# A change to a kernel

A Trainium2 kernel in raw Bass. Each change is traced through the code before it is run; then its result is given, and at the end why.

## The inputs

From the reference program:

~~~python
D_MODEL = 1024
BATCH = 1
SEQ = 256
DEPTH = 2
N_Q_HEADS = 16
N_KV_HEADS = 2
HEAD_DIM = 64
WINDOW = 128
ATT_BLOCK = 128
GLA_HEADS = 4
GLA_DK = 128
GLA_DV = 256
GLA_RANK = 16
GLA_GATE_NORMALIZER = 16.0
GLA_CHUNK = 16
D_FF = 2816
N_MOD = 9
EPS = 1e-6
ATT_Q_W = N_Q_HEADS * HEAD_DIM
ATT_KV_W = N_KV_HEADS * HEAD_DIM
GLA_K_W = GLA_HEADS * GLA_DK
GLA_V_W = GLA_HEADS * GLA_DV
IN_SPLIT_SIZES = (ATT_Q_W, ATT_KV_W, ATT_KV_W, GLA_K_W, GLA_K_W, GLA_V_W, GLA_RANK, GLA_V_W, D_MODEL, D_MODEL)
IN_COLS = ATT_Q_W + 2 * ATT_KV_W + 2 * GLA_K_W + 2 * GLA_V_W + GLA_RANK + 2 * D_MODEL
kernel_name = 'hybrid_swa_gla_macaron_adaln'
_drawn_inputs = setup_inputs
def setup_inputs(seed: int = 0) -> dict:
    key = jax.random.key(seed)
    ks = jax.random.split(key, 20)
    def w(k, shape, fan_in, gain=1.0):
        return jax.random.normal(k, shape, jnp.float32) * (gain * fan_in ** -0.5)
    def norm_gain(k, shape):
        return 1.0 + 0.02 * jax.random.normal(k, shape, jnp.float32)
    L = DEPTH
    return {
        'x': jax.random.normal(ks[0], (BATCH, SEQ, D_MODEL), jnp.float32),
        'c': jax.random.normal(ks[1], (BATCH, D_MODEL), jnp.float32),
        'ada_w': w(ks[2], (L, D_MODEL, N_MOD * D_MODEL), D_MODEL, 0.5),
        'ada_b': 0.02 * jax.random.normal(ks[3], (L, N_MOD * D_MODEL), jnp.float32),
        'norm1': norm_gain(ks[4], (L, D_MODEL)),
        'ffn1_w_in': w(ks[5], (L, D_MODEL, 2 * D_FF), D_MODEL),
        'ffn1_w_out': w(ks[6], (L, D_FF, D_MODEL), D_FF),
        'norm_mix': norm_gain(ks[7], (L, D_MODEL)),
        'mix_w_in': w(ks[8], (L, D_MODEL, IN_COLS), D_MODEL),
        'attn_sinks': jax.random.normal(ks[9], (L, N_Q_HEADS), jnp.float32),
        'gla_w_gate': w(ks[10], (L, GLA_RANK, GLA_K_W), GLA_RANK),
        'gla_b_gate': 0.1 * jax.random.normal(ks[11], (L, GLA_K_W), jnp.float32),
        'gla_out_norm': norm_gain(ks[12], (L, GLA_DV)),
        'mix_w_out': w(ks[13], (L, D_MODEL, D_MODEL), D_MODEL),
        'norm2': norm_gain(ks[14], (L, D_MODEL)),
        'ffn2_w_in': w(ks[15], (L, D_MODEL, 2 * D_FF), D_MODEL),
        'ffn2_w_out': w(ks[16], (L, D_FF, D_MODEL), D_FF),
        'final_norm': norm_gain(ks[17], (D_MODEL,)),
    }
def setup_inputs(seed=0):
    import zlib
    import numpy as np
    out = dict(_drawn_inputs(seed))
    spreads = {}
    factors = {'norm1': 8.0,
     'norm_mix': 8.0,
     'attn_sinks': 64.0,
     'gla_b_gate': 7.801,
     'gla_out_norm': 8.0,
     'norm2': 8.0,
     'final_norm': 8.115}
    for name, (base, spread) in spreads.items():
        noise = np.random.default_rng([zlib.crc32(name.encode()), seed]).standard_normal(out[name].shape)
        drawn = base * np.exp(spread * noise) if base else spread * noise
        out[name] = __import__('jax').numpy.asarray(drawn.astype(out[name].dtype))
    for name, factor in factors.items():
        out[name] = (out[name] * factor).astype(out[name].dtype)
    return out
~~~

## The kernel

This version passes the check below. Parts that the changes do not touch are left out, as marked.

~~~python
from contextlib import ExitStack
import concourse.bass as bass
from concourse import mybir
F32 = mybir.dt.float32
F32R = mybir.dt.float32r
I32 = mybir.dt.int32
ALU = mybir.AluOpType
ACT = mybir.ActivationFunctionType
AX_X = mybir.AxisListType.X
P = 128
L = 2
D = 1024
KD = D // P
SEQ = 256
T = SEQ // P
D_FF = 2816
FC = 256
NJ = D_FF // FC
HEADS, DH, GROUP = 16, 64, 8
GH, DK, DV, RANK = 4, 128, 256, 16
CH = 16
NC = P // CH
EPS = 1e-6
MASKED = -1e30
RSQRT_SEED = float(0x5F3759DF)
UNIT = 2048
KA = 4
QKV0 = RANK + 2 * 128
N_CHUNK = 13
MIX_UNITS = 2 * N_CHUNK + KD // 2
NS = 3
MQ = MIX_UNITS // NS
FFN_UNITS = (NJ, NJ, NJ - 1)
NSEQ = [2 * n + MQ for n in FFN_UNITS]
ADA_W = 3 * D
C_VB0, C_LKV, C_Q, C_VB1, C_KB, C_QB, C_R, C_GB, C_GA = 0, 1, 2, 4, 5, 6, 7, 9, 11
TRANSPOSED = (C_KB, C_QB, C_Q, C_Q + 1)
HEAD_ORDER = [0, 1, 2, 3, 8, 9, 10, 11, 4, 5, 6, 7, 12, 13, 14, 15]
ADA_AT = ((0, 0), (2, 2), (4, 4), (6, 7), (9, 9), (11, 12), (14, 15), (17, 18))
SPLIT_FIRST = (5, 11, 21, 22)
def mix_plan():
    steps = {
        4: [("gate_z",)], 5: [("gate_log",)], 11: [("gate_exp",), ("ks_diff", 0)], 12: [("k_turn",), ("ks_mul", 0)],
        13: [("q_exp",), ("state",)], 18: [("lin_rms", 0)],
        22: [("lin_norm", 0), ("lin_rms", 1), ("lin_norm", 1)],
    }
    for r in range(4):
        for at, what in ((14, "a"), (15, "o")):
# ... lines 49 to 56 left out
    split_lo = {u: [("split_lo", u + NS - 1)] for u in range(22)}
    split_lo[22] = [("split_lo", 24), ("split_lo", 25)]
# ... lines 59 to 83 left out
PLAN = mix_plan()
class Signal:
    def __init__(self, sem, per_layer, before=0, by=1):
        self.sem, self.per_layer, self.before, self.by = sem, per_layer, before, by
    def at(self, layer, n):
        return layer * (self.per_layer * self.by) + (n + self.before) * self.by
class Chain:
    def __init__(self, engine, sem, per_layer):
        self.engine, self.sem, self.per_layer = engine, sem, per_layer
        self.before, self.start, self.n = 0, 0, 0
    def enter(self, layer):
        self.before = self.n
        self.start, self.n = layer * self.per_layer + self.before, 0
    def leave(self):
        assert self.n == self.per_layer, (self.n, self.per_layer)
        self.start, self.n = L * self.per_layer + self.before, 0
    def link(self, ins):
        self.n += 1
        ins.then_inc(self.sem, 1)
        self.engine.wait_ge(self.sem, self.start + self.n)
NEWTON_THREES = (3.0, 12.0, 768.0)
NEWTON_SCALE = 2.0 ** 26
ACT_CHAIN, DVE_CHAIN = 2, 108
def trunk(nc, x_in, cond_in, stream0, stream1, stream2, w_last, ada_first, ada_w, ada_bias, gains, sinks, gate_w, gate_b,
          gla_gain, final_gain, out):
    w_stream = (stream0, stream1, stream2)
    with ExitStack() as ctx:
        def sb(name, shape, dt=F32):
            return ctx.enter_context(nc.sbuf_tensor(name, shape, dt))
        def signal(name, per_layer, before=0, by=1):
            return Signal(ctx.enter_context(nc.semaphore(name)), per_layer, before, by)
        w_raw = [sb(f"w_raw{s}", [P, UNIT]) for s in range(NS)]
        w_hi = [sb(f"w_hi{s}", [P, UNIT], F32R) for s in range(NS)]
        w_lo = [sb(f"w_lo{s}", [P, UNIT], F32R) for s in range(NS)]
# ... lines 118 to 136 left out
        gla_gain_row = sb("gla_gain_row", [P, DV])
        att_mask = sb("att_mask", [P, 3 * P])
        gla_mask = sb("gla_mask", [P, P])
        with ExitStack() as ffn_ctx:
            silu_g = ffn_ctx.enter_context(nc.sbuf_tensor("silu_g", [P, T, FC], F32))
            hidden = ffn_ctx.enter_context(nc.sbuf_tensor("hidden", [P, T, FC], F32))
            hid_hi = ffn_ctx.enter_context(nc.sbuf_tensor("hid_hi", [P, 2, SEQ], F32R))
            hid_lo = ffn_ctx.enter_context(nc.sbuf_tensor("hid_lo", [P, 2, SEQ], F32R))
            last_raw = ffn_ctx.enter_context(nc.sbuf_tensor("last_raw", [P, UNIT], F32))
            last_hi = ffn_ctx.enter_context(nc.sbuf_tensor("last_hi", [P, UNIT], F32R))
            last_lo = ffn_ctx.enter_context(nc.sbuf_tensor("last_lo", [P, UNIT], F32R))
        with ExitStack() as first_ctx:
            ada_stage = [first_ctx.enter_context(nc.sbuf_tensor(f"ada_stage{k}", [P, 2 * D], F32)) for k in range(KD)]
            diag = [first_ctx.enter_context(nc.sbuf_tensor(f"diag{t}", [P, P], F32)) for t in range(T)]
# ... lines 151 to 156 left out
        w_gates = sb("w_gates", [P, T, D])
# ... lines 158 to 176 left out
        ps = ctx.enter_context(nc.psum_tensor("ps", [P, 8, 512], F32))
        SUMS, HID, Y = 3, 2, 4
        SCORES, TURNED, LIN = 4, 5, 6
        HID_PARTS = NJ + 2
        const_in = signal("const_in", 0, by=16)
        stage_in = [signal(f"stage_in{k}", 0, by=16) for k in range(KD)]
        raw_in = [signal(f"raw_in{s}", NSEQ[s], by=16) for s in range(NS)]
        last_in = signal("last_in", 2, by=16)
        ada_in = signal("ada_in", 3 * KD, by=16)
        seeded = [signal(f"seeded{m}", 3, by=16) for m in range(3)]
        layer_in = signal("layer_in", 4, by=16)
        out_sent = signal("out_sent", 0, by=16)
        made = signal("made", 0)
        acc_cleared = signal("acc_cleared", 3)
        keys_cleared = signal("keys_cleared", 0)
        cond_ready = signal("cond_ready", 0)
        hi_done = [signal(f"hi_done{s}", NSEQ[s]) for s in range(NS)]
        half_hi_done = signal("half_hi_done", 2)
        last_hi_done = signal("last_hi_done", 2)
        squared = signal("squared", 3 * T)
        h_mod_act = signal("h_mod_act", 3 * T)
        h_hi_done = signal("h_hi_done", 3 * T * 2)
        silu_done = signal("silu_done", 2 * NJ * T)
        hid_hi_done = signal("hid_hi_done", 2 * HID_PARTS)
        gate_row_done = signal("gate_row_done", 6)
        act_chain = ctx.enter_context(nc.semaphore("act_chain"))
# ... lines 203 to 228 left out
        dve_chain = ctx.enter_context(nc.semaphore("dve_chain"))
# ... lines 230 to 237 left out
        th_used = signal("th_used", 6)
# ... lines 239 to 261 left out
        FFN1, MIX, FFN2 = range(3)
        q0 = {FFN1: [0, 0, 0], MIX: list(FFN_UNITS), FFN2: [n + MQ for n in FFN_UNITS]}
        ffn_no = {FFN1: 0, FFN2: 1}
        MADE = 9
        CONSTS = 4
        def bank_of(c):
            return 2 * (c % 2)
        def flat(ap):
            return ap.rearrange("p a b -> p (a b)")
        def chunk_done(engine, layer, c):
            u = 2 * c + 1
            engine.wait_ge(used[u % NS].sem, used[u % NS].at(layer, q0[MIX][u % NS] + u // NS + 1))
        def hid_no(f, j, t=1):
            if isinstance(j, int) and j == 0:
                return f * HID_PARTS + 1 + t
            if isinstance(j, int) and j == NJ - 1:
                return f * HID_PARTS + NJ + 1 + t
            return f * HID_PARTS + j + 2
        def hid_bank(j, t):
            return ps[:, 1 if (j, t) == (0, 0) else HID, :].rearrange("p (k i) -> p k i", k=2)[:, :, t * P:(t + 1) * P]
        def half_of(buf, t, half):
            return buf[:, half * KA:(half + 1) * KA, t * P:(t + 1) * P]
        def as_tiles(ap):
            return ap.rearrange("p (k i) -> p k i", i=P)
        block = ctx.enter_context(nc.Block())
        @block.sync
        def _(sp):
            sp.dma_start(cond[:, :], cond_in).then_inc(const_in.sem, 16)
            sp.dma_start(gain_cols[:, :, :], gains).then_inc(const_in.sem, 16)
            sp.dma_start(x[:, :, :], x_in).then_inc(const_in.sem, 16)
            sp.wait_ge(first_cleared.sem, 1)
            sp.dma_start(ada_acc[0:1, 1:3, :], ada_bias[0:1, 1:3, :]).then_inc(const_in.sem, 16)
            for k in range(KD):
                sp.dma_start(ada_stage[k][:, :], ada_first[k]).then_inc(stage_in[k].sem, 16)
            def load(s, layer, q):
                sp.wait_ge(lo_done[s].sem, lo_done[s].at(layer, q))
                sp.dma_start(w_raw[s][:, :], w_stream[s][bass.ds(layer * NSEQ[s] + q, 1)].rearrange("a p n -> p (a n)"))\
                    .then_inc(raw_in[s].sem, 16)
            def load_ada(layer, n):
                sp.wait_ge(ada_used.sem, ada_used.at(layer, n))
                sp.dma_start(ada_raw[:, :], ada_w[bass.ds(layer * (3 * KD) + n, 1)].rearrange("a p n -> p (a n)"))\
                    .then_inc(ada_in.sem, 16)
            def ffn(layer, stage):
                q = q0[stage]
                for s in range(NS):
                    load(s, layer, q[s])
                load(0, layer, q[0] + 1)
                load(1, layer, q[1] + 1)
                load_ada(layer, stage * KD)
                with sp.Fori(1, KD) as j:
                    load(0, layer, q[0] + 1 + j)
                    load(1, layer, q[1] + 1 + j)
                    load(2, layer, q[2] + j)
                    load_ada(layer, stage * KD + j)
                sp.dma_start(last_raw[:, :], w_last[bass.ds(layer * 2 + ffn_no[stage], 1)]
                             .rearrange("a p n -> p (a n)")).then_inc(last_in.sem, 16)
                with sp.Fori(KD, NJ - 1) as j:
                    load(0, layer, q[0] + 1 + j)
                    load(1, layer, q[1] + 1 + j)
                    load(2, layer, q[2] + j)
            with sp.Fori(0, L) as layer:
                ffn(layer, FFN1)
                for dst, src in ((sink_rows, sinks), (gate_weight, gate_w), (gate_bias, gate_b), (gla_gain_row, gla_gain)):
                    sp.dma_start(dst[:, :], src[bass.ds(layer, 1)].rearrange("a p n -> p (a n)"))\
                        .then_inc(layer_in.sem, 16)
                for u in range(2 * NS - 1):
                    load(u % NS, layer, q0[MIX][u % NS] + u // NS)
                load_ada(layer, MIX * KD)
                for what, *arg in PLAN:
                    if what == "split_lo" and arg[0] + NS < MIX_UNITS:
                        u = arg[0] + NS
                        load(u % NS, layer, q0[MIX][u % NS] + u // NS)
                    elif what == "ada" and 2 in arg[1] and arg[0] + 1 < KD:
                        load_ada(layer, MIX * KD + arg[0] + 1)
                ffn(layer, FFN2)
            for s in (0, 1):
                load(s, L, 0)
            sp.wait_ge(ada_used.sem, ada_used.at(L, 0))
            sp.dma_start(ada_raw[:, 0:D], final_gain).then_inc(const_in.sem, 16)
            for t in range(T):
                sp.wait_ge(final_done.sem, t + 1)
                sp.dma_start(out[t * P:(t + 1) * P, :], xn[:, t, :]).then_inc(out_sent.sem, 16)
            sp.wait_ge(out_sent.sem, T * 16)
        @block.gpsimd
        def _(pool):
            def seed(n):
                pool.memset(ada_acc[:, :, :], 0.0).then_inc(acc_cleared.sem, 1)
                pool.wait_ge(acc_cleared.sem, n)
                for m in range(3):
                    pool.dma_start(ada_acc[0:1, m, :], ada_bias[n:n + 1, m, :]).then_inc(seeded[m].sem, 16)
            pool.memset(ident[:, :], 0.0).then_inc(made.sem, 1)
            pool.memset(ones[:, :], 1.0).then_inc(made.sem, 1)
            pool.memset(att_mask[:, :], 0.0).then_inc(made.sem, 1)
            pool.memset(gla_mask[:, :], 1.0).then_inc(made.sem, 1)
            pool.wait_ge(made.sem, 4)
            pool.affine_select(out=ident[:, :], in_=ident[:, :], compare_op=ALU.not_equal, fill=1.0, base=0,
                               pattern=[[-1, P]], channel_multiplier=1).then_inc(made.sem, 1)
            pool.affine_select(out=att_mask[:, 0:P], in_=att_mask[:, 0:P], compare_op=ALU.is_gt, fill=MASKED,
                               base=0, pattern=[[1, P]], channel_multiplier=-1).then_inc(made.sem, 1)
            for i in (1, 2):
                pool.affine_select(out=att_mask[:, i * P:(i + 1) * P], in_=att_mask[:, i * P:(i + 1) * P],
                                   compare_op=ALU.is_ge, fill=MASKED, base=0, pattern=[[-1, P]],
                                   channel_multiplier=1).then_inc(made.sem, 1)
            pool.affine_select(out=gla_mask[:, :], in_=gla_mask[:, :], compare_op=ALU.is_ge, fill=0.0, base=0,
                               pattern=[[1, P]], channel_multiplier=-1).then_inc(made.sem, 1)
            pool.wait_ge(stage_used.sem, KD)
            pool.memset(k_scaled[:, :, :, :], 0.0).then_inc(keys_cleared.sem, 1)
            for n in range(3 * L):
                pool.wait_ge(cols_sum.sem, cols_sum.at(0, n))
                seed(n + 1)
        @block.scalar
        def _(act):
            chain = Chain(act, act_chain, ACT_CHAIN)
            def split_hi(s, layer, q):
                act.wait_ge(raw_in[s].sem, raw_in[s].at(layer, q + 1))
                act.wait_ge(used[s].sem, used[s].at(layer, q))
                act.activation(w_hi[s][:, :], w_raw[s][:, :], ACT.Copy).then_inc(hi_done[s].sem, 1)
            def square(layer, n, t):
                act.wait_ge(x_ready.sem, x_ready.at(layer, (n - 1) * T + t + 1))
                act.activation(xn[:, t, :], x[:, t, :], ACT.Square, accum_out=sum_sq[:, t:t + 1])\
                    .then_inc(squared.sem, 1)
            def prepare(layer, n, t):
                act.wait_ge(x_tr.sem, x_tr.at(layer, (n * T + t) * 2 + 2))
                act.wait_ge(mods_ready.sem, mods_ready.at(layer, n))
                for half, mod in enumerate((h_mod_dve, h_mod_act)):
                    for k in range(KA + 2 * half, KA + 2 * half + 2):
                        last = act.activation(xn[:, t, k * P:(k + 1) * P],
                                              ps[:, 2 * t + 1, (k - KA) * P:(k - KA + 1) * P], ACT.Identity,
                                              bias=mod_shift[:, k:k + 1], scale=mod_scale[:, k:k + 1])
                    if half == 1:
                        last.then_inc(h_mod_act.sem, 1)
                    act.wait_ge(mod.sem, mod.at(layer, n * T + t + 1))
                    act.activation(half_of(h_hi, t, half), as_tiles(xn[:, t, half * 512:(half + 1) * 512]), ACT.Copy)\
                        .then_inc(h_hi_done.sem, 1)
            def gate_half(layer, stage, half):
                act.wait_ge(gate_sum.sem, gate_sum.at(layer, 2 * stage + half + 1))
                act.activation(gate_row[:, half * 512:(half + 1) * 512], ps[:, SUMS, :], ACT.Copy,
                               scale=1.0 if stage == MIX else 0.5).then_inc(gate_row_done.sem, 1)
            def ffn(layer, stage):
                q, f = q0[stage], ffn_no[stage]
                def hid_part(j):
                    act.wait_ge(hid_tr.sem, hid_tr.at(layer, hid_no(f, j)))
                    act.wait_ge(used[2].sem, used[2].at(layer, q[2] + j))
                    act.activation(flat(hid_hi[:, :, :]), ps[:, HID, :], ACT.Copy).then_inc(hid_hi_done.sem, 1)
                def hid_tile(j, t):
                    act.wait_ge(hid_tr.sem, hid_tr.at(layer, hid_no(f, j, t)))
                    if j and t == 0:
                        act.wait_ge(down_t0.sem, down_t0.at(layer, f + 1))
                    elif j:
                        act.wait_ge(used[2].sem, used[2].at(layer, q[2] + NJ - 1))
                    act.activation(hid_hi[:, :, t * P:(t + 1) * P], hid_bank(j, t), ACT.Copy)\
                        .then_inc(hid_hi_done.sem, 1)
                def silu(j, t, first=False):
                    if t == 0:
                        act.wait_ge(gu0_done.sem, gu0_done.at(layer, f * NJ + j + 1))
                    else:
                        act.wait_ge(used[1].sem, used[1].at(layer, q[1] + j + 1))
                    if not first:
                        act.wait_ge(hidden_done.sem, hidden_done.at(layer, (f * NJ + j) * T + t + 1 - T))
                    act.activation(silu_g[:, t, :], ps[:, t, 0:FC], ACT.Silu).then_inc(silu_done.sem, 1)
# ... lines 422 to 428 left out
                for half, done in enumerate((half_hi_done, hi_done[0])):
                    cols = slice(half * UNIT // 2, (half + 1) * UNIT // 2)
                    act.activation(w_hi[0][:, cols], w_raw[0][:, cols], ACT.Copy).then_inc(done.sem, 1)
                silu(0, 1, first=True)
                split_hi(1, layer, q[1] + 1)
                def step(j):
                    split_hi(0, layer, q[0] + j + 1)
                    for t in range(T):
                        silu(j, t)
                    split_hi(1, layer, q[1] + j + 1)
                    split_hi(2, layer, q[2] + j)
# ... lines 440 to 444 left out
                act.wait_ge(last_in.sem, last_in.at(layer, f + 1))
                act.activation(last_hi[:, :], last_raw[:, :], ACT.Copy).then_inc(last_hi_done.sem, 1)
                gate_half(layer, stage, 0)
                hid_part(NJ - 2)
                split_hi(0, layer, q[0] + NJ)
                for t in range(T):
                    silu(NJ - 1, t)
                split_hi(1, layer, q[1] + NJ)
                hid_tile(NJ - 1, 0)
                gate_half(layer, stage, 1)
                square(layer, stage + 1, 0)
                hid_tile(NJ - 1, 1)
                if stage == FFN1:
                    split_hi(2, layer, q[2] + NJ - 1)
                prepare(layer, stage + 1, 0)
            def mix(layer):
                square(layer, MIX, 1)
                prepare(layer, MIX, 1)
                for what, *arg in PLAN:
                    if what == "split_hi":
                        u = arg[0]
                        split_hi(u % NS, layer, q0[MIX][u % NS] + u // NS)
                    elif what == "evac":
                        c, b = arg[0], bank_of(arg[0])
                        if c == C_QB:
                            continue
                        chunk_done(act, layer, c)
                        if c == C_LKV:
                            act.activation(lr_t[0:RANK], ps[0:RANK, b, 0:SEQ], ACT.Copy)
                            act.activation(k_t[:, :], ps[:, b, SEQ:2 * SEQ], ACT.Copy)
                            act.activation(flat(v_att[:, :, :]), ps[:, b + 1, 0:SEQ], ACT.Copy).then_inc(evac_act.sem, 1)
                        elif c == C_KB:
                            act.activation(flat(kb_t[:, :, :]), flat(ps[:, b:b + 2, :]), ACT.Copy)\
# ... lines 478 to 482 left out
                        elif c in (C_VB0, C_VB1):
                            o = 0 if c == C_VB0 else 512
                            act.activation(vb[:, :, o:o + 512], ps[:, b:b + 2, :], ACT.Copy).then_inc(evac_act.sem, 1)
                        else:
                            n = c - C_R
                            if n:
                                act.wait_ge(th_used.sem, th_used.at(layer, n))
                            else:
                                act.wait_ge(q_ready.sem, q_ready.at(layer, 1))
# ... lines 492 to 507 left out
                    elif what == "k_turn":
                        act.wait_ge(k_state_tr.sem, k_state_tr.at(layer, 1))
                        act.activation(k_state_t[:, :], ps[:, LIN, :], ACT.Copy).then_inc(k_state_t_done.sem, 1)
                    elif what == "state":
                        act.wait_ge(state_mm.sem, state_mm.at(layer, 1))
                        act.activation(state[:, :], flat(ps[:, LIN:LIN + 2, :]), ACT.Copy).then_inc(state_done.sem, 1)
                    elif what == "ks_diff":
                        act.wait_ge(ks_diff.sem, ks_diff.at(layer, arg[0] + 1))
# ... lines 516 to 531 left out
                    elif what == "head":
# ... lines 533 to 540 left out
                        if 2 <= i:
                            h = HEAD_ORDER[i - 2]
                            act.wait_ge(turned.sem, turned.at(layer, i))
                            act.activation(xn[:, :, h * DH:(h + 1) * DH],
                                           ps[:, TURNED, 3 * P:4 * P].rearrange("p (t d) -> p t d", t=T),
                                           ACT.Copy).then_inc(att_out.sem, 1)
                        if 1 <= i <= HEADS:
                            act.wait_ge(turned.sem, turned.at(layer, i))
# ... lines 549 to 575 left out
                chain.enter(layer)
                ffn(layer, FFN1)
                mix(layer)
                ffn(layer, FFN2)
            chain.leave()
            square(L, 0, 1)
        @block.vector
        def _(dve):
            chain = Chain(dve, dve_chain, DVE_CHAIN)
            def split_lo(s, layer, q):
                dve.wait_ge(hi_done[s].sem, hi_done[s].at(layer, q + 1))
                dve.tensor_tensor(w_lo[s][:, :], w_raw[s][:, :], w_hi[s][:, :].bitcast(F32), ALU.subtract)\
                    .then_inc(lo_done[s].sem, 1)
            def rsqrt(y, v, tmp, sums, width):
                chain.link(dve.tensor_scalar(v, sums, 1.0 / width, EPS, ALU.mult, ALU.add))
                chain.link(dve.tensor_scalar(y.bitcast(I32), v.bitcast(I32), -0.5, RSQRT_SEED, ALU.mult, ALU.add))
                for n in range(3):
                    chain.link(dve.scalar_tensor_tensor(out=tmp, in0=y, scalar=-0.5, in1=y, op0=ALU.mult, op1=ALU.mult))
                    chain.link(dve.tensor_tensor(tmp, tmp, v, ALU.mult))
                    last = dve.scalar_tensor_tensor(out=y, in0=tmp, scalar=1.5, in1=y, op0=ALU.add, op1=ALU.mult)
                    if n < 2:
                        chain.link(last)
                return last
            def norm(layer, n, t):
                v, y = newton[:, 0, t:t + 1], rstd[:, t:t + 1]
                r = newton[:, 1, t:t + 1]
                dve.wait_ge(squared.sem, squared.at(layer, n * T + t + 1))
                chain.link(dve.tensor_scalar(v, sum_sq[:, t:t + 1], NEWTON_SCALE / D, NEWTON_SCALE * EPS,
                                             ALU.mult, ALU.add))
                chain.link(dve.tensor_scalar(y.bitcast(I32), v.bitcast(I32), -0.5, RSQRT_SEED - 2.0 ** 31,
                                             ALU.mult, ALU.add))
                for three in NEWTON_THREES:
                    chain.link(dve.scalar_tensor_tensor(out=r, in0=y, scalar=y, in1=v, op0=ALU.mult, op1=ALU.mult))
                    chain.link(dve.scalar_tensor_tensor(out=y, in0=r, scalar=three, in1=y, op0=ALU.subtract,
                                                        op1=ALU.mult))
            def norm_diag(layer, n, t):
                norm(layer, n, t)
                dve.tensor_scalar(diag[t][:, :], ident[:, :], rstd[:, t:t + 1], None, ALU.mult)\
                    .then_inc(diag_done.sem, 1)
            def prepare(layer, n, t):
                dve.wait_ge(mods_ready.sem, mods_ready.at(layer, n))
                dve.wait_ge(x_tr.sem, x_tr.at(layer, (n * T + t) * 2 + 1))
                for k in range(KA):
                    last = dve.tensor_scalar(xn[:, t, k * P:(k + 1) * P], ps[:, 2 * t, k * P:(k + 1) * P],
                                             mod_scale[:, k:k + 1], mod_shift[:, k:k + 1], ALU.mult, ALU.add)
                last.then_inc(h_mod_dve.sem, 1)
                for half in range(2):
                    dve.wait_ge(h_hi_done.sem, h_hi_done.at(layer, (n * T + t) * 2 + half + 1))
                    dve.tensor_tensor(half_of(h_lo, t, half), as_tiles(xn[:, t, half * 512:(half + 1) * 512]),
                                      half_of(h_hi, t, half).bitcast(F32), ALU.subtract).then_inc(h_ready.sem, 1)
            def residual(layer, stage, t):
                if t == 0:
                    dve.wait_ge(gate_row_done.sem, gate_row_done.at(layer, 2 * stage + 2))
                    dve.wait_ge(y0_done.sem, y0_done.at(layer, stage + 1))
                elif stage == MIX:
                    dve.wait_ge(used[2].sem, used[2].at(layer, q0[MIX][2] + MQ))
                else:
                    dve.wait_ge(last_used.sem, last_used.at(layer, ffn_no[stage] + 1))
                chain.link(dve.tensor_tensor(xn[:, t, :], flat(ps[:, Y + 2 * t:Y + 2 * t + 2, :]), gate_row[:, :],
                                             ALU.mult))
                dve.tensor_tensor(x[:, t, :], x[:, t, :], xn[:, t, :], ALU.add).then_inc(x_ready.sem, 1)
            def next_stage(layer, stage):
                take_mods(layer, stage, layer * 3 + (stage + 1))
                prepare(layer, stage + 1, 0)
                residual(layer, stage, 1)
            def add_ada(layer, stage, k, vectors=(0, 1, 2)):
                n = stage * KD + k
                dve.wait_ge(ada_in.sem, ada_in.at(layer, n + 1))
                dve.wait_ge(ada_used.sem, ada_used.at(layer, n))
                col = cond[:, k:k + 1] if isinstance(k, int) else cond[:, bass.ds(k, 1)]
                for m in vectors:
                    last = dve.scalar_tensor_tensor(out=ada_acc[:, m, :], in0=ada_raw[:, m * D:(m + 1) * D], scalar=col,
                                                    in1=ada_acc[:, m, :], op0=ALU.mult, op1=ALU.add)
                if 2 in vectors:
                    last.then_inc(ada_used.sem, 1)
            def take_mods(layer, stage, n_gain):
                dve.wait_ge(cols_sum.sem, cols_sum.at(layer, stage + 1))
                dve.tensor_copy(mod_shift[:, :], ps[:, SUMS, 0:KD])
                gain = gain_cols[:, n_gain:n_gain + 1, :] if isinstance(n_gain, int) else gain_cols[:, bass.ds(n_gain, 1), :]
                dve.scalar_tensor_tensor(out=mod_scale[:, :], in0=ps[:, SUMS, KD:2 * KD], scalar=1.0,
                                         in1=flat(gain), op0=ALU.add, op1=ALU.mult).then_inc(mods_ready.sem, 1)
            def ffn(layer, stage):
                q, f = q0[stage], ffn_no[stage]
                def hid_part(j):
                    dve.wait_ge(hid_hi_done.sem, hid_hi_done.at(layer, hid_no(f, j)))
                    dve.tensor_tensor(flat(hid_lo[:, :, :]), ps[:, HID, :], flat(hid_hi[:, :, :]).bitcast(F32),
                                      ALU.subtract).then_inc(hid_ready.sem, 1)
                def hid_tile(j, t):
                    dve.wait_ge(hid_hi_done.sem, hid_hi_done.at(layer, hid_no(f, j, t)))
                    rows = (slice(None), slice(None), slice(t * P, (t + 1) * P))
                    dve.tensor_tensor(hid_lo[rows], hid_bank(j, t), hid_hi[rows].bitcast(F32), ALU.subtract)\
                        .then_inc(hid_ready.sem, 1)
                def gated(j, t):
                    dve.wait_ge(silu_done.sem, silu_done.at(layer, (f * NJ + j) * T + t + 1))
                    dve.tensor_tensor(hidden[:, t, :], silu_g[:, t, :], ps[:, t, FC:2 * FC], ALU.mult)\
                        .then_inc(hidden_done.sem, 1)
                def step(j):
                    split_lo(0, layer, q[0] + j + 1)
                    for t in range(T):
                        gated(j, t)
                    split_lo(1, layer, q[1] + j + 1)
                    split_lo(2, layer, q[2] + j)
# ... lines 678 to 684 left out
                for half in range(2):
                    if half == 0:
                        dve.wait_ge(half_hi_done.sem, half_hi_done.at(layer, f + 1))
                    else:
                        dve.wait_ge(hi_done[0].sem, hi_done[0].at(layer, q[0] + 2))
                    cols = slice(half * UNIT // 2, (half + 1) * UNIT // 2)
                    last = dve.tensor_tensor(w_lo[0][:, cols], w_raw[0][:, cols], w_hi[0][:, cols].bitcast(F32),
# ... lines 692 to 719 left out
            def mix(layer):
                norm_diag(layer, MIX, 1)
                prepare(layer, MIX, 1)
                for m in range(3):
                    dve.wait_ge(seeded[m].sem, seeded[m].at(layer, MIX + 1))
                dve.wait_ge(layer_in.sem, layer_in.at(layer, 4))
                chain.link(dve.tensor_scalar(gla_gain_row[:, :], gla_gain_row[:, :], 0.25, None, ALU.mult))
                for what, *arg in PLAN:
                    if what == "split_lo":
                        u = arg[0]
                        split_lo(u % NS, layer, q0[MIX][u % NS] + u // NS)
                    elif what == "ada":
                        add_ada(layer, MIX, *arg)
                    elif what == "evac":
                        c, b = arg[0], bank_of(arg[0])
                        if c == C_QB:
                            chunk_done(dve, layer, c)
                            dve.tensor_scalar(flat(qb_t[:, :, :]), flat(ps[:, b:b + 2, :]), DK ** -0.5, None, ALU.mult)\
                                .then_inc(evac_dve.sem, 1)
                        if c < C_R:
                            continue
                        n, o = c - C_R, 512 * ((c - C_R) % 2)
                        cols = (slice(None), slice(None), slice(o, o + 512))
                        dve.wait_ge(tanh_done.sem, tanh_done.at(layer, n + 1))
                        if c < C_GB:
                            dve.scalar_tensor_tensor(out=w_gates[cols], in0=th_buf, scalar=1.0, in1=ps[:, b:b + 2, :],
                                                     op0=ALU.add, op1=ALU.mult).then_inc(th_used.sem, 1)
                        elif c < C_GA:
                            dve.scalar_tensor_tensor(out=w_gates[cols], in0=th_buf, scalar=1.0, in1=w_gates[cols],
                                                     op0=ALU.add, op1=ALU.mult).then_inc(th_used.sem, 1)
                            dve.wait_ge(th_used.sem, th_used.at(layer, n + 1))
                            for t in range(T):
                                part = w_gates[:, t, o:o + 512].rearrange("p (h v) -> p h v", v=DV)
                                last = dve.tensor_tensor(part, part, gla_gain_row[:, :].rearrange("p (a v) -> p a v", a=1)
                                                         .broadcast_to([P, 512 // DV, DV]), ALU.mult)
                            chain.link(last)
                        else:
                            dve.scalar_tensor_tensor(out=xn[cols], in0=th_buf, scalar=1.0, in1=xn[cols],
                                                     op0=ALU.add, op1=ALU.mult).then_inc(th_used.sem, 1)
                            dve.wait_ge(th_used.sem, th_used.at(layer, n + 1))
                            dve.tensor_tensor(xn[cols], xn[cols], vb[cols], ALU.add).then_inc(merged.sem, 1)
                    elif what == "gate_z":
                        dve.wait_ge(z_mm.sem, z_mm.at(layer, 1))
                        for h in range(GH):
                            last = dve.tensor_scalar(z_buf[:, h, :], ps[:, LIN + h // 2, (h % 2) * SEQ:(h % 2 + 1) * SEQ],
                                                     gate_bias[:, h:h + 1], None, ALU.add)
                        last.then_inc(z_done.sem, 1)
                    elif what == "gate_log":
# ... lines 768 to 776 left out
                        dve.tensor_tensor(k_state[:, :, :], g_cum[:, :, P - 1:P].broadcast_to([P, GH, P]),
                                          g_cum[:, :, 0:P], ALU.subtract).then_inc(diffs_done.sem, 1)
                        by_chunk = flat(g_cum[:, :, :]).rearrange("p (c i) -> p c i", i=CH)
                        dve.tensor_tensor(flat(z_buf[:, :, :]).rearrange("p (c i) -> p c i", i=CH), by_chunk,
                                          by_chunk[:, :, 0:1].broadcast_to([P, GH * SEQ // CH, CH]),
                                          ALU.subtract).then_inc(diffs_done.sem, 1)
                    elif what == "gate_exp":
                        dve.wait_ge(exps_done.sem, exps_done.at(layer, 1))
# ... lines 785 to 824 left out
                                          gla_mask[:, :].rearrange("p (a i) -> p a i", a=1).broadcast_to([P, 2, P]),
                                          ALU.mult).then_inc(a_ready.sem, 1)
                    elif what == "lin_rms":
                        t = arg[0]
                        heads = slice(t * GH, (t + 1) * GH)
                        dve.wait_ge(lin_squared.sem, lin_squared.at(layer, 2 * t + 2))
                        chain.link(rsqrt(gla_rstd[:, heads], gla_nt[:, 0, heads], gla_nt[:, 1, heads], gla_ss[:, heads], DV))
                    elif what == "lin_norm":
                        t = arg[0]
                        for h in range(GH):
                            o, w = (b[:, t, h * DV:(h + 1) * DV] for b in (vb, w_gates))
                            last = dve.scalar_tensor_tensor(out=o, in0=o, scalar=gla_rstd[:, t * GH + h:t * GH + h + 1],
                                                            in1=w, op0=ALU.mult, op1=ALU.mult)
                        chain.link(last)
                    elif what == "head" and arg[0] < HEADS:
                        i = arg[0]
                        p, h = probs[i % 2], HEAD_ORDER[i]
                        dve.wait_ge(scores_mm.sem, scores_mm.at(layer, i + 1))
                        if i >= 2:
# ... lines 844 to 852 left out
                    elif what == "att_norm":
# ... lines 854 to 857 left out
                        dve.wait_ge(soft_ready.sem, soft_ready.at(layer, done))
                        dve.tensor_tensor(part, neg_max[:, heads, :], sinks_twice, ALU.add).then_inc(sink_diff.sem, 1)
                        dve.wait_ge(sink_exp_done.sem, sink_exp_done.at(layer, arg[0] + 1))
                        chain.link(dve.tensor_tensor(part, row_sum[:, heads, :], part, ALU.add))
# ... lines 862 to 917 left out
        def _(pe):
            def product(o, lhs, rhs, start, stop, shared=False):
                for n, (a, b) in enumerate(((0, 0), (1, 0), (0, 1))):
                    last = pe.matmul(o, lhs[a], rhs[b], start=start and n == 0, stop=stop and n == 2,
                                     skip_group_check=shared)
                return last
            def unit_ready(s, layer, q):
                pe.wait_ge(lo_done[s].sem, lo_done[s].at(layer, q + 1))
            def prepare(layer, n, t):
                pe.wait_ge(diag_done.sem, diag_done.at(layer, n * T + t + 1))
                for half in range(2):
                    for k in range(KA):
                        o = (half * KA + k) * P
                        last = pe.matmul(ps[:, 2 * t + half, k * P:(k + 1) * P], x[:, t, o:o + P], diag[t][:, :],
                                         start=True, stop=True)
                    last.then_inc(x_tr.sem, 1)
            def h_is_ready(layer, n, t, half):
                pe.wait_ge(h_ready.sem, h_ready.at(layer, (n * T + t) * 2 + half + 1))
            def h_tile(k, t):
                return [part[:, k, t * P:(t + 1) * P] for part in (h_hi, h_lo)]
            def w_cols(s, a, b):
                return [part[s][:, a:b] for part in (w_hi, w_lo)]
            def down(t, parts, w, k0, start, stop, sums=False):
                for k in range(2):
                    for n in range(2):
                        if sums:
                            sum_cols(2 * k + n)
                        o = (2 * k + n) * 512
                        last = product(ps[:, Y + 2 * t + n, :], [a[:, k0 + k, t * P:(t + 1) * P] for a in parts],
                                       [part[:, o:o + 512] for part in w], start=start and k == 0, stop=stop and k == 1)
                return last
            def sum_gate(layer, stage, half):
                if half:
                    pe.wait_ge(gate_row_done.sem, gate_row_done.at(layer, 2 * stage + 1))
                else:
                    pe.wait_ge(ada_used.sem, ada_used.at(layer, (stage + 1) * KD))
                pe.matmul(ps[:, SUMS, :], ones[:, :], ada_acc[:, 0, half * 512:(half + 1) * 512], start=True, stop=True)\
                    .then_inc(gate_sum.sem, 1)
            def sum_cols(quarter):
                for i in range(quarter * KD // 2, (quarter + 1) * KD // 2):
                    m, k = 1 + i // KD, i % KD
                    last = pe.matmul(ps[:, SUMS, i:i + 1], ada_acc[:, m, k * P:(k + 1) * P], ones[:, 0:1],
                                     start=True, stop=True)
                if quarter == 3:
                    last.then_inc(cols_sum.sem, 1)
            def ffn(layer, stage):
                q, f = q0[stage], ffn_no[stage]
                def up(j, half, t):
                    for k in range(KA):
                        last = product(ps[:, t, :], h_tile(half * KA + k, t), w_cols(half, k * 512, (k + 1) * 512),
                                       start=half == 0 and k == 0, stop=half == 1 and k == KA - 1)
                    if t == 1:
                        last.then_inc(used[half].sem, 1)
                    elif half == 1:
                        last.then_inc(gu0_done.sem, 1)
                def up0(j):
                    unit_ready(0, layer, q[0] + j)
                    for t in range(T):
                        pe.wait_ge(hidden_done.sem, hidden_done.at(layer, (f * NJ + j) * T + t + 1 - T))
                        up(j, 0, t)
                def up1(j):
                    unit_ready(1, layer, q[1] + j)
                    for t in range(T):
                        up(j, 1, t)
                def turn(j, t, bank=HID):
                    pe.wait_ge(hidden_done.sem, hidden_done.at(layer, (f * NJ + j) * T + t + 1))
                    for k in range(2):
                        last = pe.transpose(ps[:, bank, k * SEQ + t * P:k * SEQ + (t + 1) * P],
                                            hidden[:, t, k * P:(k + 1) * P], ident[:, :])
                    return last
                def turns(j):
                    turn(j, 0)
                    turn(j, 1).then_inc(hid_tr.sem, 1)
                def hid_is_ready(j, t=1):
                    pe.wait_ge(hid_ready.sem, hid_ready.at(layer, hid_no(f, j, t)))
                def downs(j):
                    hid_is_ready(j)
                    unit_ready(2, layer, q[2] + j)
                    for t in range(T):
                        last = down(t, (hid_hi, hid_lo), (w_hi[2], w_lo[2]), 0, False, False)
                    last.then_inc(used[2].sem, 1)
# ... lines 999 to 1013 left out
                hid_is_ready(0, 1)
                down(1, (hid_hi, hid_lo), (w_hi[2], w_lo[2]), 0, True, False).then_inc(used[2].sem, 1)
                with pe.Fori(2, NJ - 1) as j:
                    up0(j)
# ... lines 1018 to 1038 left out
            def evacuated(layer, c):
                if c == C_QB:
                    pe.wait_ge(evac_dve.sem, evac_dve.at(layer, 1))
                elif c < C_R:
                    pe.wait_ge(evac_act.sem, evac_act.at(layer, c + 1))
                elif c < C_GB:
                    pe.wait_ge(th_used.sem, th_used.at(layer, c - C_R + 1))
                else:
                    pe.wait_ge(tanh_done.sem, tanh_done.at(layer, c - C_R + 1))
            def turn_merged(layer, half):
                pe.wait_ge(merged.sem, merged.at(layer, half + 1))
                for t in range(T):
                    for k in range(KA):
                        last = pe.transpose(ps[:, 2 - 2 * half + t, k * P:(k + 1) * P],
                                            xn[:, t, half * 512 + k * P:half * 512 + (k + 1) * P], ident[:, :])
                last.then_inc(mrg_tr.sem, 1)
# ... lines 1055 to 1179 left out
                def out_unit(n, tiles):
                    u = 2 * N_CHUNK + n
                    unit_ready(u % NS, layer, q0[MIX][u % NS] + u // NS)
                    for t in tiles:
                        last = down(t, (h_hi, h_lo), (w_hi[u % NS], w_lo[u % NS]), 2 * n, n == 0, n == KD // 2 - 1)
                        if t == 1:
                            last.then_inc(used[u % NS].sem, 1)
                    return last
# ... lines 1188 to 1213 left out
def kernel(**inputs):
# ... lines 1215 to 1218 left out
    def tiles(w):
        return w.reshape(w.shape[0] // P, P, w.shape[1]).transpose(1, 0, 2)
    stream = [np.zeros((L * n + 1, P, UNIT), np.float32) for n in NSEQ]
    last = np.empty((L * 2, P, UNIT), np.float32)
    sizes = (HEADS * DH, 2 * DH, 2 * DH, GH * DK, GH * DK, GH * DV, RANK, GH * DV, D, D)
    at = [0]
# ... lines 1225 to 1230 left out
    for layer in range(L):
# ... lines 1232 to 1269 left out
    def cols(v):
        return v.reshape(-1, P).T
# ... lines 1272 to 1291 left out
    args = [nc.dram_tensor(k, v.shape, mybir.dt.from_np(v.dtype), kind="ExternalInput").ap() for k, v in arrays.items()]
    out = nc.dram_tensor("out", (SEQ, D), F32, kind="ExternalOutput").ap()
# ... lines 1294 to 1297 left out
~~~

## The check

Each version is built for the chip and then run in the instruction-level simulator with its race detector on. The run must end, and the outputs must be finite and agree with the reference within bounds. A version can fail by a data race, a semaphore race, a deadlock, NaN or inf, wrong values, a read of memory that it has not written, or a refusal by the build. The simulator fills memory that was never written with NaN and refuses most reads of bytes that still belong to an earlier tile.

## Change 1, to the kernel above

~~~diff
--- before.py
+++ after.py
@@ -35,6 +35,8 @@
 ADA_W = 3 * D
 C_VB0, C_LKV, C_Q, C_VB1, C_KB, C_QB, C_R, C_GB, C_GA = 0, 1, 2, 4, 5, 6, 7, 9, 11
 TRANSPOSED = (C_KB, C_QB, C_Q, C_Q + 1)
+def mix_width(u):
+    return KA * QKV0 if u // 2 == C_LKV else UNIT
 HEAD_ORDER = [0, 1, 2, 3, 8, 9, 10, 11, 4, 5, 6, 7, 12, 13, 14, 15]
 ADA_AT = ((0, 0), (2, 2), (4, 4), (6, 7), (9, 9), (11, 12), (14, 15), (17, 18))
 SPLIT_FIRST = (5, 11, 21, 22)
@@ -103,7 +105,7 @@
         self.engine.wait_ge(self.sem, self.start + self.n)
 NEWTON_THREES = (3.0, 12.0, 768.0)
 NEWTON_SCALE = 2.0 ** 26
-ACT_CHAIN, DVE_CHAIN = 2, 108
+ACT_CHAIN, DVE_CHAIN = 2, 106
 def trunk(nc, x_in, cond_in, stream0, stream1, stream2, w_last, ada_first, ada_w, ada_bias, gains, sinks, gate_w, gate_b,
           gla_gain, final_gain, out):
     w_stream = (stream0, stream1, stream2)
@@ -189,6 +191,7 @@
         made = signal("made", 0)
         acc_cleared = signal("acc_cleared", 3)
         keys_cleared = signal("keys_cleared", 0)
+        gain_done = signal("gain_done", 2)
         cond_ready = signal("cond_ready", 0)
         hi_done = [signal(f"hi_done{s}", NSEQ[s]) for s in range(NS)]
         half_hi_done = signal("half_hi_done", 2)
@@ -293,9 +296,10 @@
             sp.dma_start(ada_acc[0:1, 1:3, :], ada_bias[0:1, 1:3, :]).then_inc(const_in.sem, 16)
             for k in range(KD):
                 sp.dma_start(ada_stage[k][:, :], ada_first[k]).then_inc(stage_in[k].sem, 16)
-            def load(s, layer, q):
+            def load(s, layer, q, width=UNIT):
                 sp.wait_ge(lo_done[s].sem, lo_done[s].at(layer, q))
-                sp.dma_start(w_raw[s][:, :], w_stream[s][bass.ds(layer * NSEQ[s] + q, 1)].rearrange("a p n -> p (a n)"))\
+                sp.dma_start(w_raw[s][:, 0:width],
+                             w_stream[s][bass.ds(layer * NSEQ[s] + q, 1)].rearrange("a p n -> p (a n)")[:, 0:width])\
                     .then_inc(raw_in[s].sem, 16)
             def load_ada(layer, n):
                 sp.wait_ge(ada_used.sem, ada_used.at(layer, n))
@@ -325,7 +329,7 @@
                     sp.dma_start(dst[:, :], src[bass.ds(layer, 1)].rearrange("a p n -> p (a n)"))\
                         .then_inc(layer_in.sem, 16)
                 for u in range(2 * NS - 1):
-                    load(u % NS, layer, q0[MIX][u % NS] + u // NS)
+                    load(u % NS, layer, q0[MIX][u % NS] + u // NS, mix_width(u))
                 load_ada(layer, MIX * KD)
                 for what, *arg in PLAN:
                     if what == "split_lo" and arg[0] + NS < MIX_UNITS:
@@ -367,15 +371,24 @@
             pool.wait_ge(stage_used.sem, KD)
             pool.memset(k_scaled[:, :, :, :], 0.0).then_inc(keys_cleared.sem, 1)
             for n in range(3 * L):
+                if n % 3 == MIX:
+                    layer = n // 3
+                    for half in range(2):
+                        pool.wait_ge(th_used.sem, th_used.at(layer, C_GB + half - C_R + 1))
+                        for t in range(T):
+                            part = w_gates[:, t, half * 512:(half + 1) * 512].rearrange("p (h v) -> p h v", v=DV)
+                            last = pool.tensor_tensor(part, part, gla_gain_row[:, :].rearrange("p (a v) -> p a v", a=1)
+                                                      .broadcast_to([P, 512 // DV, DV]), ALU.mult)
+                        last.then_inc(gain_done.sem, 1)
                 pool.wait_ge(cols_sum.sem, cols_sum.at(0, n))
                 seed(n + 1)
         @block.scalar
         def _(act):
             chain = Chain(act, act_chain, ACT_CHAIN)
-            def split_hi(s, layer, q):
+            def split_hi(s, layer, q, width=UNIT):
                 act.wait_ge(raw_in[s].sem, raw_in[s].at(layer, q + 1))
                 act.wait_ge(used[s].sem, used[s].at(layer, q))
-                act.activation(w_hi[s][:, :], w_raw[s][:, :], ACT.Copy).then_inc(hi_done[s].sem, 1)
+                act.activation(w_hi[s][:, 0:width], w_raw[s][:, 0:width], ACT.Copy).then_inc(hi_done[s].sem, 1)
             def square(layer, n, t):
                 act.wait_ge(x_ready.sem, x_ready.at(layer, (n - 1) * T + t + 1))
                 act.activation(xn[:, t, :], x[:, t, :], ACT.Square, accum_out=sum_sq[:, t:t + 1])\
@@ -455,7 +468,7 @@
                 square(layer, stage + 1, 0)
                 hid_tile(NJ - 1, 1)
                 if stage == FFN1:
-                    split_hi(2, layer, q[2] + NJ - 1)
+                    split_hi(2, layer, q[2] + NJ - 1, mix_width(2))
                 prepare(layer, stage + 1, 0)
             def mix(layer):
                 square(layer, MIX, 1)
@@ -463,7 +476,7 @@
                 for what, *arg in PLAN:
                     if what == "split_hi":
                         u = arg[0]
-                        split_hi(u % NS, layer, q0[MIX][u % NS] + u // NS)
+                        split_hi(u % NS, layer, q0[MIX][u % NS] + u // NS, mix_width(u))
                     elif what == "evac":
                         c, b = arg[0], bank_of(arg[0])
                         if c == C_QB:
@@ -582,9 +595,10 @@
         @block.vector
         def _(dve):
             chain = Chain(dve, dve_chain, DVE_CHAIN)
-            def split_lo(s, layer, q):
+            def split_lo(s, layer, q, width=UNIT):
                 dve.wait_ge(hi_done[s].sem, hi_done[s].at(layer, q + 1))
-                dve.tensor_tensor(w_lo[s][:, :], w_raw[s][:, :], w_hi[s][:, :].bitcast(F32), ALU.subtract)\
+                dve.tensor_tensor(w_lo[s][:, 0:width], w_raw[s][:, 0:width], w_hi[s][:, 0:width].bitcast(F32),
+                                  ALU.subtract)\
                     .then_inc(lo_done[s].sem, 1)
             def rsqrt(y, v, tmp, sums, width):
                 chain.link(dve.tensor_scalar(v, sums, 1.0 / width, EPS, ALU.mult, ALU.add))
@@ -727,7 +741,7 @@
                 for what, *arg in PLAN:
                     if what == "split_lo":
                         u = arg[0]
-                        split_lo(u % NS, layer, q0[MIX][u % NS] + u // NS)
+                        split_lo(u % NS, layer, q0[MIX][u % NS] + u // NS, mix_width(u))
                     elif what == "ada":
                         add_ada(layer, MIX, *arg)
                     elif what == "evac":
@@ -747,12 +761,6 @@
                         elif c < C_GA:
                             dve.scalar_tensor_tensor(out=w_gates[cols], in0=th_buf, scalar=1.0, in1=w_gates[cols],
                                                      op0=ALU.add, op1=ALU.mult).then_inc(th_used.sem, 1)
-                            dve.wait_ge(th_used.sem, th_used.at(layer, n + 1))
-                            for t in range(T):
-                                part = w_gates[:, t, o:o + 512].rearrange("p (h v) -> p h v", v=DV)
-                                last = dve.tensor_tensor(part, part, gla_gain_row[:, :].rearrange("p (a v) -> p a v", a=1)
-                                                         .broadcast_to([P, 512 // DV, DV]), ALU.mult)
-                            chain.link(last)
                         else:
                             dve.scalar_tensor_tensor(out=xn[cols], in0=th_buf, scalar=1.0, in1=xn[cols],
                                                      op0=ALU.add, op1=ALU.mult).then_inc(th_used.sem, 1)
@@ -831,6 +839,7 @@
                         chain.link(rsqrt(gla_rstd[:, heads], gla_nt[:, 0, heads], gla_nt[:, 1, heads], gla_ss[:, heads], DV))
                     elif what == "lin_norm":
                         t = arg[0]
+                        dve.wait_ge(gain_done.sem, gain_done.at(layer, 2))
                         for h in range(GH):
                             o, w = (b[:, t, h * DV:(h + 1) * DV] for b in (vb, w_gates))
                             last = dve.scalar_tensor_tensor(out=o, in0=o, scalar=gla_rstd[:, t * GH + h:t * GH + h + 1],
~~~

### Trace

**Step 1. The diff, hunk by hunk.**
- `mix_width(u)`: new helper, 1088 or 2048 columns.
- `DVE_CHAIN` 108 to 106.
- `gain_done`: new signal, 2 per layer.
- `load`: `width` limits the columns of `w_raw[s]` and of the stream row.
- Mix preload (u = 0..4) passes `mix_width(u)`.
- gpsimd loop: for `n % 3 == MIX`, waits on `th_used`, multiplies `w_gates` by `gla_gain_row`, increments `gain_done`, ahead of the `cols_sum` wait and `seed(n + 1)`.
- `split_hi`: `width` on `w_hi`, `w_raw`; two callers pass it.
- `split_lo`: `width` on `w_lo`, `w_raw`, `w_hi`; the mix caller passes it.
- Vector `C_GB` branch loses one `th_used` wait, the two gain multiplies and `chain.link`.
- `lin_norm` gains a wait on `gain_done`.

**Step 2. Which units are narrow.** `u // 2 == C_LKV` with C_LKV = 1 gives u = 2 and 3. The width is KA * QKV0 = 4 * (16 + 256) = 1088. Unit 2 is slot 2, first mix entry; unit 3 is slot 0, second mix entry. Both are loaded by the preload `range(2 * NS - 1)` = 0..4, which passes the width. The PLAN loads use u = `arg[0] + NS`; if `split_lo` starts at 2, they start at u = 5, so a full-width load there is never a narrow unit.

**Step 3. Do all three stages agree on the width?** The high half of unit 2 is made in `ffn` at FFN1: `split_hi(2, layer, q[2] + NJ - 1, mix_width(2))`. With q[2] = 0 and NJ = 11 that is entry 10, and `q0[MIX][2]` is FFN_UNITS[2] = 10, so it is unit 2. The low half comes from `split_lo[0] = [("split_lo", 2)]`. Unit 3 goes through PLAN calls with `mix_width(u)`. The sizes agree.

**Step 4. Does anything read columns 1088 to 2047 of those units?** The C_LKV matmuls are in the left-out lines of the tensor block. The evacuations of that chunk take RANK rows, 128 keys and 128 values, which is 272 columns per k, and four k give exactly 1088. The printed lines point to a packed layout, but the consumer is unseen. The semaphore counts do not change: each load still adds 16 to `raw_in`, each split still adds 1.

**Step 5. Chain count.** The removed `chain.link(last)` ran for c in C_GB..C_GA - 1 = 9 and 10, twice per layer. 108 - 2 = 106 matches, so the assertion in `leave` has no new reason to fail.

**Step 6. Is the vector engine's own ordering kept after the removed wait?** Chunk 9 (n = 2) reads `w_gates` columns 0:512, written by n = 0. The vector engine waits `tanh_done.at(layer, 3)`, and the scalar engine starts that evacuation only after `act.wait_ge(th_used.sem, th_used.at(layer, n))` = 2. Both C_R writes are therefore complete. The same chain covers n = 3. `lin_norm` then reads the products behind `gain_done.at(layer, 2)` = 2 in layer 0, which both halves must have incremented.

**Step 7. Operands of the moved multiply.** `w_gates` and `gla_gain_row` are both SBUF, so the rule that GpSimd has no PSUM access is not touched. Half 0 waits `th_used.at(0, 9 + 0 - 7 + 1)` = 3, half 1 waits 4; these are the writes of columns 0:512 and 512:1024. The slices match. The 0.25 scaling of `gla_gain_row` is linked on the vector engine before PLAN, so it is complete before the third `th_used` increment. The two multiplies of one half cover different t, and each element stays in its own partition. `last.then_inc` sits on t = 1 only. The Trainium skill ("GPSIMD Engine Reference") says each Q7 core begins its share of the next instruction when its share of the previous one is done, and that an instruction's completion gates only waiters on its own semaphore. A core handles its own partitions in order, so t = 1 finishing on all cores follows t = 0 being processed there.

**Step 8. Where does the new work sit in the gpsimd queue?** `FFN1, MIX, FFN2 = range(3)` makes MIX 1. The trips in layer 0 are:
- n = 0: not MIX; wait on `cols_sum`; `seed(1)`, which takes each `seeded[m]` to 16.
- n = 1: MIX; first `pool.wait_ge(th_used.sem, 3)`, two multiplies, `th_used` >= 4, two multiplies; only then the `cols_sum` wait and `seed(2)`, which would take `seeded[m]` to 32.
- n = 2: `seed(3)`, to 48.

The question is whether anything needed for `th_used` to reach 3 needs `seed(2)`.

**Step 9. Who raises `th_used`, and behind what?** Its printed increments are in the vector engine's `mix`, inside `for what, *arg in PLAN`, one for each of chunks 7 to 12; six per layer matches `signal("th_used", 6)`. Before that loop stands:
`for m in range(3): dve.wait_ge(seeded[m].sem, seeded[m].at(layer, MIX + 1))`.
`seeded` is declared with 3 per layer, `by=16`, `before` 0. For layer 0 the threshold is (1 + 1) * 16 = 32.

**Step 10. Can 32 be reached some other way?** `seed` is the only printed incrementer of `seeded`, and the gpsimd block is printed whole. The initial bias rows go out from sync under `const_in`, not `seeded`. Six calls of `seed` make 96 = 2 * 3 * 16, exactly the declared total, leaving no room for another source. Before the change, n = 1 went straight to `cols_sum`, met at the end of FFN1, and delivered 32.

**Step 11. The cycle.** The vector engine stands at `seeded` >= 32 while it is 16. Gpsimd stands at `th_used` >= 3 while it is 0, and the DMAs that would lift `seeded` are behind it in its queue. The vector queue is strict FIFO by the Trainium skill ("TensorE: Matmul & The Clock Gate"), so its PLAN work cannot overtake the wait. Neither moves. The remaining engines then stop for lack of `lo_done` and `raw_in`.

**Step 12. Other places, briefly.** The `lin_norm` wait and the next layer's reload of `gla_gain_row` are never reached. Nothing before layer 0's mix is altered in a way that would fail earlier: in FFN1 all loads keep full width, and the narrow split of unit 2 reads only loaded columns.

**Step 13. Weighing.** The unseen C_LKV consumer is a small uncertainty about values that cannot be met first. The cycle between `seeded` and `th_used` does not depend on timing and occurs in layer 0. The forecast is a deadlock at the start of the first mix stage.

Verdict before the run: it deadlocks (chance of passing: 2 in 100).

### Result

The version deadlocked.

~~~text
DeadlockException: Deadlock detected!
simulate(): machine quiescent with 45 timeline(s) still parked — deadlock:
  core 0 I-2136: parked on SemWait { wait: SyncWait { sync_type: semaphore, id: 114, ant_name: Some("seeded0"), wait_mode: sem_ge_reg, wait_value: None, wait_reg: Some("DVE_tmp_2132") }, receive_overhead_ns: 11 }
  core 0 I-3879: parked on SemWait { wait: SyncWait { sync_type: semaphore, id: 152, ant_name: Some("lo_done2"), wait_mode: sem_ge_reg, wait_value: None, wait_reg: Some("PE_tmp_3876") }, receive_overhead_ns: 29 }
~~~

## Trying a fix

Step 11 found this cycle. I-2136, register DVE_tmp_2132, is the vector engine on seeded0, at threshold 32 by step 9; I-3879, on lo_done2, is the tensor engine starved downstream. Only two of 45 timelines are shown. Gpsimd must issue seed(2) before waiting on th_used.

~~~diff
--- before.py
+++ after.py
@@ -372,4 +372,6 @@
             pool.memset(k_scaled[:, :, :, :], 0.0).then_inc(keys_cleared.sem, 1)
             for n in range(3 * L):
+                pool.wait_ge(cols_sum.sem, cols_sum.at(0, n))
+                seed(n + 1)
                 if n % 3 == MIX:
                     layer = n // 3
@@ -381,6 +383,4 @@
                                                       .broadcast_to([P, 512 // DV, DV]), ALU.mult)
                         last.then_inc(gain_done.sem, 1)
-                pool.wait_ge(cols_sum.sem, cols_sum.at(0, n))
-                seed(n + 1)
         @block.scalar
         def _(act):
~~~

seed(2) now precedes the th_used waits, so seeded reaches 32 and PLAN can raise th_used to 4. The next seed(3) needs the mix stage's column sums, which come after that. Counts stay the same, and the gain_done wait orders lin_norm and later rewrites. The unseen C_LKV consumer might read beyond column 1088, and the gpsimd products meet the race detector for the first time; both seem small risks. Chance of passing: 88 in 100.

The patched version passed the check.

The pass confirms that the cycle is gone and that the gpsimd products and the narrow widths satisfy the simulator's check; the patched version was not run on a chip. The patch cures the fault: it only moves the `cols_sum` wait and the seed ahead of the multiplies and takes back no part of the change. No run tested the narrow widths alone, and the C_LKV consumer remains unseen.

## Why change 1 failed

The rule comes from the code: a wait in an in-order queue must not stand ahead of the work that enables its increments. Before the change, the gpsimd loop waited only on `cols_sum` before each seed, and the multiplies ran on the vector engine itself, behind its own `seeded` waits.

A chip would hang as well (not run): the semaphore arithmetic is the same, and the Trainium skill ("TensorE: Matmul & The Clock Gate") describes the VectorE and GpSimdE queues as strict FIFO.

The trace in hindsight. The forecast was right, for the right cause; steps 8 to 11 decided it, and their numbers hold when recounted.

Step 4 rested on left-out lines, the C_LKV matmuls. The patched version keeps the narrow widths, so for this check that doubt closes. The same pass supports steps 5 to 7 on the chain count, the removed wait and the moved multiplies in the simulator; it settles nothing about the chip.

To carry over. When work with a wait moves into another engine's in-order queue, list what stands behind it there, and check whether the engine that raises the awaited semaphore first needs any of that, directly or through another engine; here the seed behind the gain multiplies fed the loop they waited on.
